# A change to a kernel

A Trainium2 kernel in raw Bass. Each change is traced through the code before it is run; then its result is given, and at the end why.

## The inputs

From the reference program:

~~~python
D_MODEL = 1024
BATCH = 1
SEQ = 256
DEPTH = 2
HEAD_DIM = 64
NSA_HEADS = 6
NSA_KV_GROUPS = 2
NSA_REP = NSA_HEADS // NSA_KV_GROUPS
N_BRANCH = 3
CMP_LEN = 32
CMP_STRIDE = 16
CMP_HIDDEN = 2 * HEAD_DIM
SEL_BLOCK = 64
SEL_TOP_N = 16
WINDOW = 512
NSA_Q_BLOCK = 32
MLA_HEADS = 5
MLA_Q_RANK = 256
MLA_KV_RANK = 128
MLA_NOPE_DIM = 64
MLA_ROPE_DIM = 32
MLA_V_DIM = 64
ATTN_Q_BLOCK = 128
RET_HEADS = 5
RET_CHUNK = 128
ROPE_THETA = 500000.0
PARTIAL_ROPE_DIM = HEAD_DIM // 4
RET_THETA = 10000.0
D_FF = 4 * D_MODEL
NORM_EPS = 1e-6
NEG_INF = -1e30
FORCE_SCORE = 1e9
NSA_Q_W = NSA_HEADS * HEAD_DIM
NSA_KV_W = NSA_KV_GROUPS * HEAD_DIM
NSA_GATE_W = NSA_HEADS * N_BRANCH
MLA_OUT_W = MLA_HEADS * MLA_V_DIM
RET_W = RET_HEADS * HEAD_DIM
MIX_WIDTH = NSA_Q_W + MLA_OUT_W + RET_W
IN_SIZES = (NSA_Q_W, NSA_KV_W, NSA_KV_W, NSA_KV_W, NSA_KV_W, NSA_KV_W, NSA_KV_W, NSA_GATE_W,
            MLA_Q_RANK, MLA_KV_RANK, MLA_ROPE_DIM, RET_W, RET_W, RET_W, RET_W)
CTX_LEN = 256
def setup_inputs(seed=0):
    out = dict(first_inputs(seed))
    for name, value in second_inputs(seed + 1).items():
        if name != "x":
            out[name + "_2"] = value
    return out
def setup_inputs(seed=0):
    import zlib
    import numpy as np
    out = dict(_drawn_inputs(seed))
    spreads = {}
    factors = {'ln1_gain': 2.784,
     'cmp_pos_k': 8.0,
     'mla_q_norm': 8.0,
     'mla_kv_norm': 8.0,
     'ret_gn_gain': 6.633,
     'final_gain': 2.807,
     'ctx_2': 3.464,
     'ab_b_ada_2': 8.0,
     'ab_norm_g_2': 8.0,
     'ab_conv_b_2': 8.0,
     'ab_ln_g_2': 8.0,
     'ab_ln_b_2': 8.0,
     'ab_q_norm_g_2': 8.0,
     'ab_k_norm_g_2': 8.0,
     'cd_b_ada_2': 8.0,
     'cd_norm_g_2': 7.008,
     'cd_rpb_2': 8.0}
    for name, (base, spread) in spreads.items():
        noise = np.random.default_rng([zlib.crc32(name.encode()), seed]).standard_normal(out[name].shape)
        drawn = base * np.exp(spread * noise) if base else spread * noise
        out[name] = __import__('jax').numpy.asarray(drawn.astype(out[name].dtype))
    for name, factor in factors.items():
        out[name] = (out[name] * factor).astype(out[name].dtype)
    return out
~~~

## The kernel

This version passes the check below. Parts that the changes do not touch are left out, as marked.

~~~python
from contextlib import ExitStack, contextmanager
import numpy as np
import concourse.bass as bass
from concourse import mybir
F32 = mybir.dt.float32
F32R = mybir.dt.float32r
I32 = mybir.dt.int32
ALU = mybir.AluOpType
ACT = mybir.ActivationFunctionType
AX = mybir.AxisListType
P = 128
D = 1024
KC = D // P
SEQ = 256
TT = SEQ // P
DEPTH = 2
DFF = 4 * D
# ... lines 18 to 23 stand in the diff
PART = SLAB // 4
PARTS = 3
ROW_RSTD = 56
AHEAD = 2
BANK = 512
NSA_H, NSA_G, NSA_R = 6, 2, 3
MLA_H, MLA_NOPE, MLA_PE, MLA_QK = 5, 64, 32, 96
RET_H = 5
Q0, KCMP0, KSLC0, KWIN0 = 0, 384, 512, 640
# ... lines 33 to 37 left out
NSA_PAIRS = ((0, 3), (1, 4), (2, 5))
N_CMP = (SEQ - 32) // 16 + 1
# ... lines 40 to 42 left out
AB_VAL0, AB_GATE0, AB_Q0, AB_K0, AB_V0, AB_Z0, AB_N = 0, 512, 1024, 1536, 1664, 1792, 2816
B_HEADS, B_KV = 8, 2
# ... lines 45 to 47 left out
CD_F0, CD_Q0, CD_K0, CD_V0, CD_Z0, CD_N = 0, 512, 1024, 1536, 2048, 3072
D_HEADS, C_GROUPS = 8, 4
GRID_W, ROWS, N_DR, N_DC = 64, 4, 7, 31
# ... lines 51 to 56 left out
COL_GROUPS, GROUP_COLS = 4, 32
# ... lines 58 to 65 left out
        self.engine, self.done, self.n = engine, done, 0
# ... lines 67 to 74 left out
    for key, name, at, n in uses:
# ... lines 76 to 92 left out
def build_program(nc, dram, out):
    plan, first, first_part = slab_plan()
    with ExitStack() as ctx:
# ... lines 96 to 101 left out
        ident = sbuf("ident", [P, P])
# ... lines 103 to 114 left out
        col_mask = sbuf("col_mask", [P, GRID_W])
        onehot = sbuf("onehot", [N_DC, 2 * GRID_W - 1])
        rpb = sbuf("rpb", [N_DC, 2, D_HEADS * N_DR])
        banks = ctx.enter_context(nc.psum_tensor("banks", [P, 8, BANK], F32))
# ... lines 119 to 125 left out
        padded = ctx.enter_context(nc.semaphore("padded"))
# ... lines 127 to 172 left out
        def multiply(dst, left, right, first_one, last_one, shares_bank=False):
# ... lines 174 to 178 left out
        def adapt_products(pe, layer, s, bank, signal=True):
# ... lines 180 to 211 left out
        def accumulate(dst, pairs):
            n = len(pairs)
            for i, (lhsT, rhs) in enumerate(pairs):
                mm = nc.tensor.matmul(dst, lhsT, rhs, start=(i == 0), stop=(i == n - 1))
            return mm
# ... lines 217 to 329 left out
                def _(sp):
                    load_behind(sp, key, n_slabs)
                @block.gpsimd
                def _(pool):
                    norm["gpsimd"](pool)
# ... lines 335 to 357 left out
                def _(dve):
                    norm["vector"](dve)
                    for q in range(4 * n_slabs):
                        split_own(split_lo, dve, key, q)
                    split_ahead(split_lo, dve, key)
        def multiply_slab(pe, key, s, hidden, width, tiles, norm=None):
            hi, lo = hidden
            for q in range(4):
# ... lines 366 to 370 left out
                for kk in range(2):
                    k = 2 * q + kk
                    for t in tiles:
                        cols = slice(t * P, (t + 1) * P)
                        mm = multiply(banks[:, 4 * (s % 2) + t, 0:width], (hi[:, k, cols], lo[:, k, cols]),
                                      (wh[:, kk, 0:width], wl[:, kk, 0:width]), k == 0, k == KC - 1)
# ... lines 377 to 389 stand in the diff
                        if g >= 8:
                            pe.wait_ge((copied0, copied1)[g % 2], (g - 8) // 2 + 1)
                        for j, src in enumerate(blocks):
                            w = src.shape[-1]
                            mm = nc.tensor.transpose(banks[0:w, g % 8, j * P:(j + 1) * P], src, ident[:])
# ... lines 395 to 402 stand in the diff
                            for copy in copies:
                                last = copy(nc.vector, banks[:, g % 8, :])
# ... lines 405 to 412 stand in the diff
                            for copy in copies:
                                last = copy(nc.scalar, banks[:, g % 8, :])
                            last.then_inc(copied1, 1)
        def copy_out(engine, dst, src, scale=None, bias=None):
# ... lines 417 to 423 left out
        def out_project(key, turned_y, tiles, gates=None):
            with stage("gated") as (gated,), nc.Block() as block:
                @block.sync
                def _(sp):
                    load_behind(sp, key, 2)
                @block.tensor
                def _(pe):
                    for s in range(2):
                        multiply_slab(pe, key, s, turned_y, BANK, tiles)
                @block.scalar
                def _(act):
                    for q in range(8):
                        split_own(split_hi, act, key, q)
                    split_ahead(split_hi, act, key)
                @block.vector
                def _(dve):
                    def add_products(s):
                        cols = slice(s * BANK, (s + 1) * BANK)
                        products_done(dve, key, s)
                        if gates is not None:
                            for t in tiles:
                                nc.vector.tensor_tensor(mixed[:, t, cols], banks[:, 4 * s + t, :],
                                                        gates[t // 2][:, cols], ALU.mult).then_inc(gated, 1)
# ... lines 447 to 457 left out
                    add_products(1)
# ... lines 459 to 465 stand in the diff
                       "turned_copied", "values_ready", "weighed", "dve_step", "aside_step") as (
# ... lines 467 to 470 left out
                def _(pe):
# ... lines 472 to 485 stand in the diff
                            pe.wait_ge(turned_copied, i - 1)
                        for c in range(units[i]["width"] // P):
                            mm = nc.tensor.transpose(banks[:, T + i % 2, c * P:(c + 1) * P],
                                                     probs[:, i % 3, c * P:(c + 1) * P], ident[:])
# ... lines 490 to 504 stand in the diff
# ... lines 505 to 507 left out
                def _(dve):
                    noted = [0]
                    def note(instruction):
                        noted[0] += 1
                        instruction.then_inc(dve_step, 1)
                        return noted[0]
# ... lines 514 to 561 stand in the diff
# ... lines 562 to 564 left out
                def _(act):
                    def exponential(i):
                        act.wait_ge(max_ready, i + 1)
                        if i >= 3:
# ... lines 569 to 578 stand in the diff
# ... lines 579 to 582 left out
                        nc.scalar.copy(probsT[:, i % 2, 0:w], banks[:, T + i % 2, 0:w]).then_inc(turned_copied, 1)
# ... lines 584 to 590 left out
        def rope_steps(dve, step, v, cos, sin, half, temps):
            T, H = v.shape[1], v.shape[2]
# ... lines 593 to 606 left out
        def first_block():
# ... lines 608 to 614 stand in the diff
                gn_gain = sb("gn_gain", [P, RET_H * HD])
                cosT, sinT = sb("cosT", [P, TT, ROPE_N]), sb("sinT", [P, TT, ROPE_N])
                nmax, total, inverse = (sb(n, [P, 6, 2]) for n in ("nmax", "total", "inverse"))
                k2 = sb("k2", [P, 2, NSA_G, P])
                flat = sb("flat", [P, 2, CMP_LP, GROUP_COLS])
                kcT, vc = sb("kcT", [P, N_CMP]), sb("vc", [N_CMP, NSA_G, HD])
                branch = sb("branch", [P, 2, TT * 18])
# ... lines 622 to 629 stand in the diff
                    latents = sb2("latents", [P, 3, SEQ])
# ... lines 631 to 641 stand in the diff
# ... lines 642 to 649 left out
                    units = []
# ... lines 651 to 662 stand in the diff
                            causal, plain_weigh(NSA_H * HD + h * HD, (0, 1))))
# ... lines 664 to 671 left out
                with nc.Block() as block:
                    @block.sync
                    def _(sp):
                        for t in range(TT):
                            sp.dma_start(x[:, t, :], dram["x"][:, t, :]).then_inc(x_here, 16)
                        sp.dma_start(ident[:], dram["ident"]).then_inc(tables_here, 16)
                        sp.dma_start(feats[:], dram["feats"]).then_inc(tables_here, 16)
                    @block.gpsimd
                    def _(pool):
                        nc.gpsimd.memset(minus_half[:], -0.5)
                        nc.gpsimd.memset(flat[:], 0.0)
                        nc.gpsimd.memset(cond_pad, 0.0).then_inc(padded, 1)
# ... lines 684 to 692 left out
                def find_angles(dve, step, angles_ready):
# ... lines 694 to 714 left out
# ... lines 715 to 726 stand in the diff
                    ln1, ln2, qn, kvn = f[:, 0:8], f[:, 8:16], f[:, 16:18], f[:, 18:19]
# ... lines 728 to 745 left out
        def scope(layer):
# ... lines 747 to 755 stand in the diff
                return nc.vector.scalar_tensor_tensor(out=here, in0=product, scalar=inverse, in1=here,
                                                      op0=ALU.mult, op1=ALU.add)
            return weigh
        def plain_weigh(column, tiles):
            def weigh(r, product, inverse):
                return nc.vector.tensor_scalar(mixed[:, tiles[r], column:column + HD], product, inverse, None, ALU.mult)
            return weigh
        def project_and_prepare(layer, hidden, widths, proj, four, cosT, sinT, gn_gain, branch, find_angles,
# ... lines 764 to 766 left out
            with stage("evacuated", "dve_step", "pool_step", "sums_ready", "rstd_ready", "tanh_ready", "gain_here",
# ... lines 768 to 820 left out
                def _(dve):
# ... lines 822 to 861 left out
# ... lines 862 to 886 stand in the diff
                                              bank[0:HD, :].rearrange("p (b s) -> p b s", b=2))]))
# ... lines 888 to 894 left out
            def latent(dst, c0, scale):
                return lambda engine, bank: copy_out(engine, dst, bank[:, c0:c0 + SEQ], scale)
# ... lines 897 to 903 stand in the diff
# ... lines 904 to 909 left out
            with stage("dve_step", "flat_ready", "partial_ready", "hidden_ready", "inner_ready", "tanh_ready",
# ... lines 911 to 914 left out
                def _(sp):
                    for i in range(first["cmp_k", layer], first["adapt1", layer]):
                        load_half(sp, i + SLOTS)
# ... lines 918 to 958 left out
                def _(dve):
# ... lines 960 to 990 left out
                    a, b = ROPE_M
                    rope(dve, step, q4[:, :, :, MLA_NOPE:MLA_QK], cosT[:, :, a:b], sinT[:, :, a:b], b - a, temps)
                    dve.wait_ge(cmp_ready, 1)
                    nc.vector.tensor_scalar(kcT[:], banks[:, 0, 384:384 + N_CMP], 0.5, None, ALU.mult)
                    nc.vector.tensor_scalar(vc[:, :, :].rearrange("p g d -> p (g d)"), banks[0:N_CMP, 0, 0:P], 0.5,
                                            None, ALU.mult)
                    if layer:
                        keep_adapted(dve, layer, 0, 7)
                @block.scalar
                def _(act):
                    nc.scalar.activation(scratch_ret(), proj[:, 0:TT, RG0:RG0 + RET_H * HD], ACT.Tanh,
                                         scale=0.5).then_inc(ret_tanh_ready, 1)
# ... lines 1003 to 1019 left out
        def compressed_attention(layer, fT, kcT, vc, cmp_add, cmp_keep, branch, four):
            N = NSA_H * TT
# ... lines 1022 to 1027 left out
            def table(m):
                return m[:, :].rearrange("p (t n) -> p t n", t=TT)[:, :, 0:N_CMP].unsqueeze(1).broadcast_to(
                    [P, NSA_H, TT, N_CMP])
            def turned(j):
                return pT[:, j * P:(j + 1) * P]
            with stage("scores_ready", "dve_step", "shifted", "exp_ready", "probs_ready", "probs_turned", "copied",
# ... lines 1034 to 1037 left out
                def _(sp):
                    load_behind(sp, ("adapt1", layer), 2)
# ... lines 1040 to 1059 left out
                def _(dve):
                    step = InOrder(dve, dve_step)
# ... lines 1062 to 1071 stand in the diff
                                            ALU.subtract).then_inc(shifted, 1)
# ... lines 1073 to 1080 left out
                    nc.vector.tensor_copy(pT[:, 0:3 * BANK].rearrange("p (b n) -> p b n", b=3),
                                          banks[0:N_CMP, 1:4, :]).then_inc(copied, 1)
# ... lines 1083 to 1099 left out
        def retain(layer, proj, fT, decay, gn_gain, four):
# ... lines 1101 to 1103 left out
            N = TT * RET_H
# ... lines 1105 to 1111 left out
                def _(sp):
                    load_behind(sp, ("adapt3", layer), 3)
                @block.scalar
                def _(act):
                    if layer == 0:
                        for s, bank in ((3, 7), (4, 0), (5, 1)):
                            keep_adapted(act, layer, s, bank)
# ... lines 1119 to 1164 left out
                def _(pool):
                    step = InOrder(pool, pool_step)
                    pool.wait_ge(sums_ready, 1)
                    step(nc.gpsimd.tensor_scalar(rstd[:, 0:N], sums[:, 16:16 + N], 1.0 / HD, EPS, ALU.mult, ALU.add))
                    nc.gpsimd.tensor_tensor(rstd[:, 0:N], rstd[:, 0:N], minus_half[:, 0:N], ALU.pow).then_inc(rstd_ready, 1)
# ... lines 1170 to 1183 left out
                def _(act):
                    for g in range(n_groups):
                        act.wait_ge(turned, g + 1)
                        nc.scalar.copy(hi[:, g * per:(g + 1) * per, 0:T * P],
                                       banks[:, g, :].rearrange("p (k s) -> p k s", k=per)).then_inc(high_ready, 1)
# ... lines 1189 to 1206 left out
                def _(sp):
                    if layer == DEPTH - 1:
                        load_const(sp, x[:, TT:2 * TT, :], dram["ctx"])
                    load_behind(sp, key, 2 * FFN_GROUPS)
                    sp.wait_ge(loaded, n_loaded[0])
                @block.gpsimd
                def _(pool):
                    norm["gpsimd"](pool)
# ... lines 1215 to 1296 left out
                def _(pe):
                    if not store:
                        turn_conditions(pe, turned)
# ... lines 1300 to 1308 left out
                def _(act):
                    nc.scalar.activation(mixed[:, 1, :], x[:, 1, :], ACT.Square,
                                         accum_out=sums[:, 1:2]).then_inc(squares_summed, 1)
# ... lines 1312 to 1329 left out
        def second_block():
            with ExitStack() as local:
                def sb(name, shape, dt=F32):
                    return local.enter_context(nc.sbuf_tensor(name, shape, dt))
# ... lines 1334 to 1338 left out
                with scope("ab") as sb2:
# ... lines 1340 to 1344 left out
                    with scope("ab") as sb3:
                        hidden = [sb3(n, [P, KC, 2 * SEQ], F32R) for n in ("h_hi", "h_lo")]
                        project_and_convolve("ab_in", hidden, proj, uT, conv_w, conv_b, head_gains, axial,
# ... lines 1348 to 1372 stand in the diff
                               lambda done: convolution_taps(uT, conv_w, conv_b, TAPS_WITH_SLABS, None, done, None))
# ... lines 1374 to 1380 left out
                with scope("cd") as sb2:
                    proj = sb2("proj", [P, 4, CD_N])
                    with scope("cd") as sb3:
                        hidden = [sb3(n, [P, KC, 2 * SEQ], F32R) for n in ("h_hi", "h_lo")]
# ... lines 1385 to 1391 stand in the diff
                    def bias_of(t, h, n=1):
                        i = t * D_HEADS + h
                        c0 = (CD_F0, CD_Z0)[i // 8] + (i % 4) * SEQ
                        return proj[:, 2 + i // 4 % 2, c0:c0 + n * SEQ]
                    with scope("cd_fourier") as sb3:
                        fgT = sb3("fgT", [P, C_GROUPS, SEQ])
# ... lines 1398 to 1407 stand in the diff
                                               bank.rearrange("p (k s) -> p k s", k=2))]))
# ... lines 1409 to 1424 stand in the diff
                with scope("cd_out") as sb2:
# ... lines 1426 to 1428 left out
        def turn_conditions(pe, turned):
# ... lines 1430 to 1432 left out
            mm.then_inc(turned, 1)
        def add_biases(dve, turned, ada_ready):
            dve.wait_ge(turned, 1)
# ... lines 1436 to 1473 left out
        def project_and_convolve(key, hidden, proj, uT, conv_w, conv_b, head_gains, axial,
# ... lines 1475 to 1479 left out
            H = B_HEADS + B_KV
            HEADS_A_PART = 8
            with stage("evacuated", "tanh_ready", "glu_ready", "glu_turned", "uT_ready", "zeroed", "tap_done",
# ... lines 1483 to 1498 left out
                def _(pool):
# ... lines 1500 to 1502 left out
                    pool.wait_ge(sums_ready, 4 * H)
# ... lines 1504 to 1510 stand in the diff
# ... lines 1511 to 1579 left out
                def _(pe):
                    spread_gates(pe, 0, 2, rows_ready)
# ... lines 1582 to 1593 left out
                def _(act):
                    copy_gates(act, 2, rows_ready)
                @block.vector
                def _(dve):
                    step = InOrder(dve, dve_step)
                    scale_heads(nc.vector, step, slice(0, 2))
                    rope(dve, step, qk[:, 0:TT, :, :], axial[:, 0, :, :], axial[:, 1, :, :], HD // 2, temps)
                @block.gpsimd
                def _(pool):
                    scale_heads(nc.gpsimd, InOrder(pool, pool_step), slice(2, 4))
# ... lines 1604 to 1611 left out
                def _(sp):
                    sp.dma_start(ln_rows[:], dram["rows"][:, 0:2 * BANK].broadcast_to([P, 2 * BANK])
                                 ).then_inc(rows_here, 16)
# ... lines 1615 to 1679 left out
                def _(act):
                    for t in range(T):
                        nc.scalar.activation(tanh_z[:, t, :], proj[:, t, z0:z0 + D], ACT.Tanh,
                                             scale=0.5).then_inc(tanh_ready, 1)
                    copy_gates(act, 1, rows_ready)
                @block.tensor
                def _(pe):
                    spread_gates(pe, 1, 1, rows_ready)
# ... lines 1688 to 1705 left out
                def _(sp):
                    for dst, name in ((wf, "w_fourier"), (dft_c, "dft_c"), (dft_t, "dft_t")):
                        sp.dma_start(dst[:], dram[name]).then_inc(tables_here, 16)
# ... lines 1709 to 1745 left out
                def _(act):
                    for b in range(C_GROUPS // 2):
                        act.wait_ge(tokens_ready, 2 * b + 2)
                        nc.scalar.copy(frT[:, 2 * b:2 * b + 2, :],
                                       banks[:, 4 + b, :].rearrange("p (g s) -> p g s", g=2)).then_inc(tokens_copied, 1)
# ... lines 1751 to 1758 left out
        def add_window(dve, bias_of, half, bank0):
            table = banks[:, bank0:bank0 + 4, 0:8 * 56].rearrange("p b (j h r) -> p r h b j", j=8, h=D_HEADS)
            b = slice(4 * half, 4 * half + 4)
            mask = col_mask[:].rearrange("p (b j) -> p b j", j=8)[:, b, :].unsqueeze(1).broadcast_to([P, 4, 4, 8])
            for t in range(TT):
# ... lines 1764 to 1771 stand in the diff
# ... lines 1772 to 1786 left out
    cols = [c for pair in NSA_PAIRS for h in pair for c in range(h * HD, (h + 1) * HD)]
# ... lines 1788 to 1791 left out
    per = MLA_NOPE + HD
# ... lines 1793 to 1823 left out
    t["col_mask"] = np.tile(np.where(ok, 0.0, NEG), (2, 1))
# ... lines 1825 to 1827 left out
    cols = list(range(AB_Q0))
# ... lines 1829 to 1831 left out
    for kv in range(B_KV):
# ... lines 1833 to 1860 left out
    for to, of in (("ab_ada", "ab_w_ada_2"), ("ab_out", "ab_w_out_2"), ("cd_ada", "cd_w_ada_2"),
                   ("cd_in", "cd_w_in_2"), ("cd_out", "cd_w_out_2")):
# ... lines 1863 to 1886 left out
~~~

## The check

Each version is built for the chip and then run in the instruction-level simulator with its race detector on. The run must end, and the outputs must be finite and agree with the reference within bounds. A version can fail by a data race, a semaphore race, a deadlock, NaN or inf, wrong values, a read of memory that it has not written, or a refusal by the build. The simulator fills memory that was never written with NaN and refuses most reads of bytes that still belong to an earlier tile.

## Change 1, to the kernel above

~~~diff
--- before.py
+++ after.py
@@ -18,6 +18,7 @@
 HD = 64
 EPS = 1e-6
 NEG = -1e30
+FAR = 3e38
 SLAB = 4096
 HALF = SLAB // 2
 SLOTS = 5
@@ -377,13 +378,8 @@
                 mm.then_inc(part_used, 1)
         def products_done(engine, key, s):
             engine.wait_ge(part_used, first_part[key] + 4 * (s + 1))
-        def transpose_groups(groups, padded=None):
-            with stage("turned", "copied0", "copied1", "cleared") as (turned, copied0, copied1, cleared), \
-                    nc.Block() as block:
-                @block.gpsimd
-                def _(pool):
-                    if padded is not None:
-                        nc.gpsimd.memset(padded[:], 0.0).then_inc(cleared, 1)
+        def transpose_groups(groups):
+            with stage("turned", "copied0", "copied1") as (turned, copied0, copied1), nc.Block() as block:
                 @block.tensor
                 def _(pe):
                     for g, (blocks, _) in enumerate(groups):
@@ -395,8 +391,6 @@
                         mm.then_inc(turned, 1)
                 @block.vector
                 def _(dve):
-                    if padded is not None:
-                        dve.wait_ge(cleared, 1)
                     for g, (_, copies) in enumerate(groups):
                         if g % 2 == 0:
                             dve.wait_ge(turned, g + 1)
@@ -405,8 +399,6 @@
                             last.then_inc(copied0, 1)
                 @block.scalar
                 def _(act):
-                    if padded is not None:
-                        act.wait_ge(cleared, 1)
                     for g, (_, copies) in enumerate(groups):
                         if g % 2 == 1:
                             act.wait_ge(turned, g + 1)
@@ -459,7 +451,7 @@
         def attend(units, buffers, aside=None):
             probs, probsT, nmax, total, inverse = buffers
             n_units = len(units)
-            S, T, O = 0, 3, 5
+            S, T, O = 0, 4, 6
             TURN, VALUES, WEIGH = 2, 4, 5
             SUMS = 6
             with stage("scores_ready", "max_ready", "probs_ready", "probs_turned",
@@ -472,14 +464,14 @@
                     def scores(i):
                         if i >= 3:
                             pe.wait_ge(probs_ready, i - 2)
-                        causal = units[i].get("causal")
-                        if causal is not None:
-                            nc.tensor.matmul(banks[:, S + i % 3, 0:3 * P], causal[0], causal[1], start=True, stop=False,
-                                             skip_group_check=True)
-                        for qT, kT, c0, n, _ in units[i]["rows"]:
-                            mm = nc.tensor.matmul(banks[:, S + i % 3, c0:c0 + n], qT, kT, start=causal is None,
-                                                  stop=True, skip_group_check=causal is not None)
-                        mm.then_inc(scores_ready, 1)
+                        pair = range(i, min(i + 2, n_units))
+                        n_rows = len(units[i]["rows"])
+                        for r in range(n_rows):
+                            for u in pair:
+                                qT, kT, c0, n, _, _ = units[u]["rows"][r]
+                                mm = nc.tensor.matmul(banks[:, S + u % 4, c0:c0 + n], qT, kT, start=True, stop=True)
+                                if r == n_rows - 1:
+                                    mm.then_inc(scores_ready, 1)
                     def turn(i):
                         pe.wait_ge(probs_ready, i + 1)
                         if i >= 2:
@@ -490,15 +482,15 @@
                         mm.then_inc(probs_turned, 1)
                     def values(i):
                         pe.wait_ge(turned_copied, i + 1)
-                        if i >= 3:
-                            pe.wait_ge(weighed, i - 2)
-                        for r, (_, _, c0, n, vs) in enumerate(units[i]["rows"]):
-                            mm = accumulate(banks[:, O + i % 3, r * HD:(r + 1) * HD],
+                        if i >= 2:
+                            pe.wait_ge(weighed, i - 1)
+                        for r, (_, _, c0, n, vs, _) in enumerate(units[i]["rows"]):
+                            mm = accumulate(banks[:, O + i % 2, r * HD:(r + 1) * HD],
                                             [(probsT[:, i % 2, c0 + c * P:c0 + (c + 1) * P], v)
                                              for c, v in enumerate(vs)])
                         mm.then_inc(values_ready, 1)
                     for i in range(n_units + VALUES):
-                        if i < n_units:
+                        if i < n_units and i % 2 == 0:
                             scores(i)
                         if TURN <= i < n_units + TURN:
                             turn(i - TURN)
@@ -514,48 +506,43 @@
                     def step_both(i, w):
                         unit = units[i] if i < n_units else None
                         done = units[w] if w >= 0 else None
-                        src = banks[:, S + i % 3, :]
-                        masked = None
+                        gates = None if done is None else done.get("gates")
+                        src = banks[:, S + i % 4, :]
                         if unit is not None:
                             dve.wait_ge(scores_ready, i + 1)
-                            if unit["mask"] is not None:
-                                m = src[:, 0:unit["mask"].free_size()]
-                                masked = note(nc.vector.scalar_tensor_tensor(
-                                    out=m, in0=m, scalar=unit["scale"], in1=unit["mask"], op0=ALU.mult, op1=ALU.add))
                         if done is not None:
                             R = len(done["rows"])
+                            here = inverse[:, w % 3, 0:R]
                             dve.wait_ge(probs_ready, w + 1)
-                            inverted = note(nc.vector.reciprocal(inverse[:, w % 3, 0:R], total[:, w % SUMS, 0:R]))
+                            inverted = note(nc.vector.reciprocal(here, total[:, w % SUMS, 0:R]))
                         if unit is not None:
-                            if masked:
-                                dve.wait_ge(dve_step, masked)
-                            if done is not None and done.get("gates") is not None:
-                                row_max(i, unit, src, 0)
-                                dve.wait_ge(dve_step, inverted)
-                                for r in range(R):
-                                    here = inverse[:, w % 3, r:r + 1]
-                                    inverted = note(nc.vector.tensor_tensor(here, here, done["gates"][r], ALU.mult))
-                                last = row_max(i, unit, src, 1)
-                            else:
-                                for r in range(len(unit["rows"])):
-                                    last = row_max(i, unit, src, r)
+                            last = row_max(i, unit, src, 0)
+                        if gates is not None:
+                            dve.wait_ge(dve_step, inverted)
+                            inverted = note(nc.vector.tensor_tensor(here, here, gates, ALU.mult))
+                        if unit is not None:
+                            for r in range(1, len(unit["rows"])):
+                                last = row_max(i, unit, src, r)
                             last.then_inc(max_ready, 1)
-                        elif done is not None and done.get("gates") is not None:
-                            dve.wait_ge(dve_step, inverted)
-                            for r in range(R):
-                                here = inverse[:, w % 3, r:r + 1]
-                                inverted = note(nc.vector.tensor_tensor(here, here, done["gates"][r], ALU.mult))
                         if done is not None:
                             dve.wait_ge(dve_step, inverted)
                             dve.wait_ge(values_ready, w + 1)
                             for r in range(R):
-                                last = done["weigh"](r, banks[:, O + w % 3, r * HD:(r + 1) * HD],
+                                last = done["weigh"](r, banks[:, O + w % 2, r * HD:(r + 1) * HD],
                                                      inverse[:, w % 3, r:r + 1])
                             last.then_inc(weighed, 1)
                     def row_max(i, unit, src, r):
-                        _, _, c0, n, _ = unit["rows"][r]
-                        return nc.vector.tensor_reduce(nmax[:, i % 3, r:r + 1], src[:, c0:c0 + n], AX.X, ALU.max,
-                                                       negate=True)
+                        _, _, c0, n, _, mask = unit["rows"][r]
+                        least = nmax[:, i % 3, r:r + 1]
+                        if mask is None:
+                            return nc.vector.tensor_reduce(least, src[:, c0:c0 + n], AX.X, ALU.min)
+                        m, so_far = mask.free_size(), FAR
+                        if m < n:
+                            so_far = nmax[:, i % 3, r + 1:r + 2]
+                            dve.wait_ge(dve_step, note(nc.vector.tensor_reduce(so_far, src[:, c0 + m:c0 + n], AX.X,
+                                                                               ALU.min)))
+                        here = src[:, c0:c0 + m]
+                        return nc.vector.tensor_tensor_reduce(here, here, mask, 1.0, so_far, ALU.add, ALU.min, least)
                     more = iter(()) if aside is None else aside(aside_step)
                     for i in range(n_units + WEIGH):
                         step_both(i, i - WEIGH)
@@ -569,10 +556,10 @@
                             act.wait_ge(probs_turned, i - 2)
                         if i >= SUMS:
                             act.wait_ge(weighed, i - SUMS + 1)
-                        src = banks[:, S + i % 3, :]
-                        for r, (_, _, c0, n, _) in enumerate(units[i]["rows"]):
+                        src = banks[:, S + i % 4, :]
+                        for r, (_, _, c0, n, _, _) in enumerate(units[i]["rows"]):
                             last = nc.scalar.activation(probs[:, i % 3, c0:c0 + n], src[:, c0:c0 + n], ACT.Exp,
-                                                        bias=nmax[:, i % 3, r:r + 1],
+                                                        scale=-1.0, bias=nmax[:, i % 3, r:r + 1],
                                                         accum_out=total[:, i % SUMS, r:r + 1])
                         last.then_inc(probs_ready, 1)
                     def copy_turned(i):
@@ -608,7 +595,7 @@
             with ExitStack() as local:
                 def sb(name, shape, dt=F32):
                     return local.enter_context(nc.sbuf_tensor(name, shape, dt))
-                causal = (sb("causal_ident", [P, P], F32R)[:], sb("causal_mask", [P, 3 * P], F32R)[:])
+                causal = sb("causal_mask", [P, 3 * P])[:]
                 cmp_add = sb("cmp_add", [P, TT * 16])
                 cmp_keep = sb("cmp_keep", [P, TT * 16])
                 feats = sb("feats", [P, DEPTH, 51])
@@ -622,8 +609,7 @@
                 decay = sb("decay", [P, RET_H, 3 * P])
                 scratch = mixed[:, 2:4, :].rearrange("p a b -> p (a b)")
                 def mixers(layer, sb2, proj, qn, kvn, pos_of):
-                    fT = sb2("fT", [P, 9, SEQ])
-                    k_padded = sb2("k_padded", [P, 2, NSA_G, SEQ])
+                    fT = sb2("fT", [P, 11, SEQ])
                     mqT, mkT = (sb2(n, [MLA_QK, MLA_H, SEQ]) for n in ("mqT", "mkT"))
                     mla_q, mla_k = (sb2(n, [P, TT, MLA_H * MLA_QK]) for n in ("mla_q", "mla_k"))
                     mla_v = sb2("mla_v", [P, TT, MLA_H * HD])
@@ -631,11 +617,11 @@
                     probs, probsT = sb2("probs", [P, 3, 3 * P]), sb2("probsT", [P, 2, 3 * P])
                     four = sb2("four", [P, 4, 640])
                     temps = [four[:, i, :] for i in range(4)]
-                    transpose_heads(proj, fT, k_padded, k2, latents, qn, kvn)
+                    transpose_heads(proj, fT, k2, latents, qn, kvn)
                     small_products(layer, proj, latents, k2, flat, pos_of, kcT, vc, mla_q, mla_k, mla_v,
                                    cosT, sinT, four)
                     groups = []
-                    for src, dst, scale in ((mla_q, mqT, MLA_QK ** -0.5), (mla_k, mkT, None)):
+                    for src, dst, scale in ((mla_q, mqT, -MLA_QK ** -0.5), (mla_k, mkT, None)):
                         for h0 in range(0, MLA_H, 2):
                             hs = range(h0, min(h0 + 2, MLA_H))
                             blocks = [src[:, t, h * MLA_QK:(h + 1) * MLA_QK] for h in hs for t in range(TT)]
@@ -651,12 +637,13 @@
                     for b, v0 in enumerate((VSLC0, VWIN0)):
                         for pair in range(3):
                             for g in range(NSA_G):
+                                lanes = slice(g * HD, (g + 1) * HD)
                                 units.append(causal_unit(
-                                    fT[:, pair, :], k_padded[:, b, g, :],
+                                    fT[lanes, pair, :], fT[lanes, 9 + b, :],
                                     [proj[:, t, v0 + g * HD:v0 + (g + 1) * HD] for t in range(TT)],
                                     causal, add_weigh(NSA_PAIRS[pair][g] * HD),
-                                    [branch[:, 0, t * 18 + NSA_PAIRS[pair][g] * 3 + b + 1:
-                                            t * 18 + NSA_PAIRS[pair][g] * 3 + b + 2] for t in range(TT)]))
+                                    branch[:, 0, :].rearrange("p (t n) -> p t n", t=TT)[
+                                        :, :, NSA_PAIRS[pair][g] * 3 + b + 1]))
                     for h in range(MLA_H):
                         units.append(causal_unit(
                             mqT[:, h, :], mkT[:, h, :], [mla_v[:, t, h * HD:(h + 1) * HD] for t in range(TT)],
@@ -715,12 +702,10 @@
                     yield
                     nc.vector.tensor_scalar(quarter, quarter, np.pi / 2, None, ALU.add).then_inc(angles_ready, 1)
                     yield
-                    nc.vector.tensor_copy(causal[0], ident[:])
-                    yield
                     nc.vector.tensor_reduce(select[:], ident[:].rearrange("p (j n) -> p n j", j=COL_GROUPS),
                                             AX.X, ALU.add)
                     yield
-                    nc.vector.tensor_copy(causal[1], mask_here)
+                    nc.vector.tensor_scalar(causal, mask_here, -1.0, None, ALU.mult)
                     yield
                 for layer in range(DEPTH):
                     f = feats[:, layer, :]
@@ -747,9 +732,9 @@
             with ExitStack() as local:
                 yield lambda name, shape, dt=F32: local.enter_context(nc.sbuf_tensor(f"{name}_{layer}", shape, dt))
         def causal_unit(qT, kT, vs, causal, weigh, gates=None):
-            return {"rows": [(qT[:, 0:P], kT[:, 0:P], 0, P, vs[0:1]),
-                             (qT[:, P:2 * P], kT[:, 0:2 * P], P, 2 * P, vs)],
-                    "width": 3 * P, "mask": None, "causal": causal, "weigh": weigh, "gates": gates}
+            return {"rows": [(qT[:, 0:P], kT[:, 0:P], 0, P, vs[0:1], causal[:, 0:P]),
+                             (qT[:, P:2 * P], kT[:, 0:2 * P], P, 2 * P, vs, causal[:, P:3 * P])],
+                    "width": 3 * P, "weigh": weigh, "gates": gates}
         def add_weigh(column):
             def weigh(t, product, inverse):
                 here = mixed[:, t, column:column + HD]
@@ -862,25 +847,21 @@
                     advance(more)
         def scratch_ret():
             return mixed[:, 0:TT, 704:704 + RET_H * HD]
-        def transpose_heads(proj, fT, k_padded, k2, latents, qn, kvn):
+        def transpose_heads(proj, fT, k2, latents, qn, kvn):
             def cols(c0, w):
                 return [proj[:, t, c0:c0 + w] for t in range(TT)]
-            def pad_keys(branch, parity):
-                lanes = slice(parity * HD, (parity + 1) * HD)
-                return lambda engine, bank: copy_out(engine, k_padded[lanes, branch, parity, :],
-                                                     bank[lanes, branch * SEQ:(branch + 1) * SEQ])
             def to_fT(b, scales=(None, None)):
                 if scales[0] == scales[1]:
                     return [lambda engine, bank: copy_out(engine, fT[:, b:b + 2, :],
                                                           bank.rearrange("p (b s) -> p b s", b=2), scales[0])]
                 return [lambda engine, bank, i=i: copy_out(engine, fT[:, b + i, :], bank[:, i * SEQ:(i + 1) * SEQ],
                                                            scales[i]) for i in range(2)]
-            q_scale = HD ** -0.5
+            q_scale = -HD ** -0.5
             order = [Q0, Q0 + P, Q0 + 2 * P, KSLC0, KWIN0, RQ0, RQ0 + P, RK0, RK0 + P]
             order[3:5] = []
             groups = [(cols(order[b], P) + cols(order[b + 1], P), to_fT(b, scales))
                       for b, scales in ((0, (q_scale, q_scale)), (2, (q_scale, None)), (4, (None, None)))]
-            groups.append((cols(KSLC0, P) + cols(KWIN0, P), [pad_keys(b, g) for b in range(2) for g in range(2)]))
+            groups.append((cols(KSLC0, P) + cols(KWIN0, P), to_fT(9)))
             groups.append((cols(order[6], P), [lambda engine, bank: copy_out(engine, fT[:, 6, :], bank[:, 0:SEQ])]))
             groups.append((cols(RQ0 + 2 * P, HD) + cols(RK0 + 2 * P, HD), [
                 lambda engine, bank: copy_out(engine, fT[0:HD, 7:9, :],
@@ -897,7 +878,7 @@
             groups.append((cols(CQ0, P) + cols(CQ0 + P, P),
                            [latent(latents[:, 0, :], 0, qn[:, 0:1]), latent(latents[:, 1, :], SEQ, qn[:, 1:2])]))
             groups.append((cols(CKV0, P), [latent(latents[:, 2, :], 0, kvn)]))
-            transpose_groups(groups, k_padded)
+            transpose_groups(groups)
         def small_products(layer, proj, latents, k2, flat, pos_of, kcT, vc, mla_q, mla_k, mla_v, cosT, sinT, four):
             h_w1, h_small = [first[name, layer] for name in ("cmp_k", "cmp_v")], first["small", layer]
             w1 = [ring[:, h % SLOTS, :].rearrange("p (l h) -> p l h", l=CMP_LP) for h in h_w1]
@@ -1062,10 +1043,10 @@
                     dve.wait_ge(scores_ready, 1)
                     for g in range(NSA_G):
                         pairs = slice(g * NSA_H // NSA_G, (g + 1) * NSA_H // NSA_G)
-                        last = nc.vector.tensor_tensor(
-                            s4[:, pairs, :, :],
-                            banks[:, 7 * g, 0:NG * N_CMP].rearrange("p (a t n) -> p a t n", t=TT, n=N_CMP),
-                            table(cmp_add)[:, pairs, :, :], ALU.add)
+                        last = nc.vector.scalar_tensor_tensor(
+                            out=s4[:, pairs, :, :],
+                            in0=banks[:, 7 * g, 0:NG * N_CMP].rearrange("p (a t n) -> p a t n", t=TT, n=N_CMP),
+                            scalar=-1.0, in1=table(cmp_add)[:, pairs, :, :], op0=ALU.mult, op1=ALU.add)
                     step(last)
                     step(nc.vector.tensor_reduce(sums[:, 0:N], s, AX.X, ALU.max))
                     nc.vector.tensor_tensor(s, s, sums[:, 0:N].unsqueeze(2).broadcast_to([P, N, N_CMP]),
@@ -1348,25 +1329,24 @@
                                              ((0, 1, 2, 3), sc[0], sh[0]))
                     with scope("ab_heads") as sb3:
                         prepare_axial_heads(proj, head_gains, axial, sb3("four", [P, 4 * 640]))
-                    hT = sb2("heads_T", [P, 4, 2 * SEQ])
-                    k_padded = sb2("k_padded", [P, B_KV, 2 * SEQ])
-                    groups = [([proj[:, t, AB_Q0 + i * P:AB_Q0 + (i + 1) * P] for t in range(4)],
-                               [lambda engine, bank, i=i: copy_out(engine, hT[:, i, :], bank)]) for i in range(4)]
-                    groups.append(([proj[:, t, AB_K0:AB_K0 + P] for t in range(4)],
-                                   [lambda engine, bank, kv=kv: copy_out(engine, k_padded[kv * HD:(kv + 1) * HD, kv, :],
-                                                                         bank[kv * HD:(kv + 1) * HD, :])
-                                    for kv in range(B_KV)]))
-                    transpose_groups(groups, k_padded)
+                    hT = sb2("heads_T", [P, 5, 2 * SEQ])
+                    transpose_groups([([proj[:, t, AB_Q0 + i * P:AB_Q0 + (i + 1) * P] for t in range(4)],
+                                       [lambda engine, bank, i=i: copy_out(engine, hT[:, i, :], bank)])
+                                      for i in range(5)])
                     units = []
-                    for h in range(B_HEADS):
-                        kv, i = h // 4, h % 4
-                        vs = [proj[:, t, AB_V0 + kv * HD:AB_V0 + (kv + 1) * HD] for t in range(4)]
+                    for i in range(B_HEADS // 2):
+                        lanes = [slice(kv * HD, (kv + 1) * HD) for kv in range(B_KV)]
+                        heads = [i + kv * B_HEADS // 2 for kv in range(B_KV)]
+                        vs = [[proj[:, t, AB_V0 + kv * HD:AB_V0 + (kv + 1) * HD] for t in range(4)]
+                              for kv in range(B_KV)]
                         for t in range(TT):
-                            units.append({"rows": [(hT[:, i, t * P:(t + 1) * P], k_padded[:, kv, :], 0, BANK, vs)],
-                                          "width": BANK, "mask": None, "weigh": plain_weigh(BANK + h * HD, (t,))})
-                        units.append({"rows": [(hT[:, i, t * P:(t + 1) * P], k_padded[:, kv, SEQ:2 * SEQ],
-                                                (t - 2) * SEQ, SEQ, vs[2:4]) for t in (2, 3)],
-                                      "width": BANK, "mask": None, "weigh": plain_weigh(BANK + h * HD, (2, 3))})
+                            for kv, (l, h) in enumerate(zip(lanes, heads)):
+                                units.append({"rows": [(hT[l, i, t * P:(t + 1) * P], hT[l, 4, :], 0, BANK, vs[kv], None)],
+                                              "width": BANK, "weigh": plain_weigh(BANK + h * HD, (t,))})
+                        for kv, (l, h) in enumerate(zip(lanes, heads)):
+                            units.append({"rows": [(hT[l, i, t * P:(t + 1) * P], hT[l, 4, SEQ:2 * SEQ],
+                                                    (t - 2) * SEQ, SEQ, vs[kv][2:4], None) for t in (2, 3)],
+                                          "width": BANK, "weigh": plain_weigh(BANK + h * HD, (2, 3))})
                     ln_rows = sb2("ln_rows", [P, 2 * BANK])
                     with scope("ab_attend") as sb3:
                         attend(units, (sb3("probs", [P, 3, BANK]), sb3("probsT", [P, 2, BANK])) + sums2,
@@ -1385,7 +1365,7 @@
                         project("cd_in", hidden, [BANK] * 6, [own, own, both, both, own, own], proj,
                                 (both, sc[1], sh[1]))
                     kT = sb2("kT", [P, 4, 2 * SEQ])
-                    q_padded = sb2("q_padded", [P, D_HEADS // 2, 2, SEQ])
+                    qT = sb2("qT", [P, D_HEADS // 2, SEQ])
                     wf = sb2("wf", [P, C_GROUPS, P])
                     dft_c = sb2("dft_c", [P, 2 * P])
                     dft_t = sb2("dft_t", [P, 2, TT, SEQ])
@@ -1398,10 +1378,9 @@
                         groups = []
                         for i in (0, 2):
                             groups.append(([proj[:, t, CD_Q0 + k * P:CD_Q0 + (k + 1) * P] for k in (i, i + 1) for t in own],
-                                           [lambda engine, bank, i=i, g=g: copy_out(
-                                               engine, q_padded[g * HD:(g + 1) * HD, i:i + 2, g, :],
-                                               bank[g * HD:(g + 1) * HD, :].rearrange("p (k s) -> p k s", k=2),
-                                               HD ** -0.5) for g in range(2)]))
+                                           [lambda engine, bank, i=i: copy_out(
+                                               engine, qT[:, i:i + 2, :],
+                                               bank.rearrange("p (k s) -> p k s", k=2), -HD ** -0.5)]))
                             groups.append(([proj[:, t, CD_F0 + k * P:CD_F0 + (k + 1) * P] for k in (i, i + 1) for t in own],
                                            [lambda engine, bank, i=i: copy_out(
                                                engine, fgT[:, i:i + 2, :],
@@ -1409,16 +1388,17 @@
                         for i in range(4):
                             groups.append(([proj[:, t, CD_K0 + i * P:CD_K0 + (i + 1) * P] for t in both],
                                            [lambda engine, bank, i=i: copy_out(engine, kT[:, i, :], bank)]))
-                        transpose_groups(groups, q_padded)
+                        transpose_groups(groups)
                         fourier_and_bias(fgT, wf, dft_c, dft_t, sb3, bias_of)
                     units = []
-                    for h in range(D_HEADS):
-                        vs = [proj[:, t, CD_V0 + h * HD:CD_V0 + (h + 1) * HD] for t in both]
+                    for k in range(D_HEADS // 2):
                         for t in own:
-                            units.append({"rows": [(q_padded[:, h // 2, h % 2, t * P:(t + 1) * P], kT[:, h // 2, :],
-                                                    0, BANK, vs)],
-                                          "width": BANK, "scale": 1.0, "mask": bias_of(t, h),
-                                          "weigh": plain_weigh(BANK + h * HD, (t,))})
+                            for h in (2 * k, 2 * k + 1):
+                                lanes = slice(h % 2 * HD, (h % 2 + 1) * HD)
+                                vs = [proj[:, t2, CD_V0 + h * HD:CD_V0 + (h + 1) * HD] for t2 in both]
+                                units.append({"rows": [(qT[lanes, k, t * P:(t + 1) * P], kT[lanes, k, :], 0, BANK, vs,
+                                                        bias_of(t, h))],
+                                              "width": BANK, "weigh": plain_weigh(BANK + h * HD, (t,))})
                     with scope("cd_attend") as sb3:
                         attend(units, (sb3("probs", [P, 3, BANK]), sb3("probsT", [P, 2, BANK])) + sums2)
                     gate_by_z(proj, 2, CD_Z0)
@@ -1504,7 +1484,7 @@
                     step(nc.gpsimd.tensor_scalar(rstd[:, 0:4 * H], sums[:, 0:4 * H], 1.0 / HD, EPS, ALU.mult, ALU.add))
                     step(nc.gpsimd.tensor_tensor(rstd[:, 0:4 * H], rstd[:, 0:4 * H], minus_half[:, 0:4 * H], ALU.pow))
                     q = rstd[:, 0:4 * H].rearrange("p (t h) -> p t h", t=4)[:, :, 0:B_HEADS]
-                    nc.gpsimd.tensor_scalar(q, q, HD ** -0.5, None, ALU.mult)
+                    nc.gpsimd.tensor_scalar(q, q, -HD ** -0.5, None, ALU.mult)
                 @block.tensor
                 def _(pe):
                     norm["tensor"](pe)
@@ -1764,8 +1744,9 @@
                 for h0 in (0, 4):
                     four = bias_of(t, h0, 4).rearrange("p (h r b j) -> p h r b j", h=4, r=ROWS, b=8)
                     for rk in range(ROWS):
-                        last = nc.vector.tensor_tensor(four[:, :, rk, b, :], table[:, rk - 2 * t + 3, h0:h0 + 4, :, :],
-                                                       mask, ALU.add)
+                        last = nc.vector.scalar_tensor_tensor(
+                            out=four[:, :, rk, b, :], in0=table[:, rk - 2 * t + 3, h0:h0 + 4, :, :], scalar=-1.0,
+                            in1=mask, op0=ALU.mult, op1=ALU.subtract)
             return last
         first_block()
         final_norm(dram["final_gain"], False)
~~~

### Trace

1. The hunks, in order.
- `FAR = 3e38` is a new constant.
- `transpose_groups` loses `padded`, the `cleared` semaphore, the Pool memset and both waits on it.
- `attend`: score banks become 0-3 (`S + u % 4`), T is 4-5, O is 6-7. `scores` issues two units at a time. `values` waits one unit later. Each row carries its own mask. `step_both` and `row_max` are rewritten around a minimum. The exponential uses `scale=-1.0`.
- `first_block`: `causal` becomes one [P, 384] F32 buffer. `fT` grows to 11 blocks and `k_padded` goes. MLA's q scale is negated, gates become a [P, 2] view, and the mask is stored negated.
- `causal_unit`, `transpose_heads`: masks go into the rows. q is negated and the keys go to `fT[:, 9:11]`.
- `compressed_attention`: the products are multiplied by -1.
- `second_block`: `heads_T` gets five blocks and `qT` replaces `q_padded`. Units are ordered in pairs on lanes 0-63 and 64-127.
- The q scale on Pool is negated. `add_window` writes the negated bias.

2. Removal of `padded`. The waits that go with it are `dve.wait_ge(cleared, 1)` and `act.wait_ge(cleared, 1)`, both deleted along with the stage name. All three callers that passed the argument drop it. Does any product still need the zeros? Contractions now take 64 lanes of both operands: `fT[lanes, pair, :]` with `fT[lanes, 9 + b, :]`, `hT[l, i, ...]` with `hT[l, 4, ...]`, and `qT[lanes, k, ...]` with `kT[lanes, k, :]`. Nothing reads padding, so this closes.

3. Who writes the new keys? `to_fT(9)` has equal scales, so it copies 512 columns into `fT[:, 9:11, :]`: KSLC at block 9 and KWIN at block 10, matching `b` = 0, 1. In `ab`, AB_Q0 + 4*128 = 1536 = AB_K0, so `i = 4` is the key block. Closed.

4. Signs. q is negated, so a score bank holds -s. The stored mask is -mask, so the sum is -(s + mask) and its minimum is -max. `exp(-1 * src + least)` gives exp(s + mask - max). The window bias is `-table - mask`, the same negation. Compressed attention restores +s with -1.0. The values are consistent.

5. PSUM banks. The pair (0, 1) on lanes 0-63 and 64-127 makes different row tiles, which the Trainium skill's PSUM page says must not write one bank at the same time. Unit 0 writes bank 0 and unit 1 writes bank 1, so the concurrent matmuls have different banks. Both units of a pair have equal row counts: two in the first block (17 units, the last alone as `range(16, 17)`), one or two within `ab`'s pairs, and one in `cd`. Closed.

6. Reuse of score banks. `scores(4)` waits `probs_ready` >= 2, which means units 0 and 1 are exponentiated, and it writes banks 0 and 1. `scores(6)` waits for 4 and writes banks 2 and 3, last used by units 2 and 3. `scores(2)` needs no wait, since banks 2 and 3 are fresh. Reuse is ordered.

7. Reuse of O banks, and deadlock. `values(2)` waits `weighed` >= 1. That is set by `step_both(5, 0)`, which needs scores of unit 5 (issued at PE trip 4) and `values(0)` (trip 4). `values(2)` stands at trip 6, so progress holds. In the middle, `values(8)` at trip 12 waits `weighed` 7, from DVE step 11, whose scores were issued at trip 10. At the end, steps past `n_units` wait for no scores. No cycle appears in the printed lines.

8. `row_max` operands. `tensor_tensor_reduce(here, here, mask, 1.0, so_far, ALU.add, ALU.min, least)` has one PSUM tensor input and one SBUF input, which the one-PSUM-input rule allows. The builder's signature is not printed. In `cd`, n = 512 and m = 256, so `so_far` is column 1, written and waited through `dve_step`. In causal rows m = n, so FAR is used.

9. Reuse of `nmax`. It is still addressed `nmax[:, i % 3, r:r + 1]`, written by DVE for unit i and read by ACT as `bias=nmax[:, i % 3, r:r + 1]`. Unit 3 therefore overwrites unit 0's column. What orders DVE's write for unit 3 after ACT's read for unit 0? In the old code `scores(3)` waited `probs_ready` >= 1 and DVE waited `scores_ready` >= 4, so the order passed through PE.

10. The same chain in the new code. PE trip 0 issues units 0 and 1. Trip 1 issues nothing, since TURN is 2. Trip 2 calls `scores(2)`, where `if i >= 3` is false, and issues units 2 and 3 before `turn(0)`. So `scores_ready` reaches 4 with no wait on `probs_ready`. On DVE, `step_both(3, -2)` has `done` None, so its only cross-engine wait there is `dve.wait_ge(scores_ready, 4)`. Steps 0-2 wait only on `scores_ready` as well. DVE then writes `nmax[:, 0, ...]` while nothing makes `exponential(0)` finish first.

11. Does `max_ready` or another wait close it? `max_ready` runs from DVE to ACT, the wrong direction. In `step_both` the DVE waits on `probs_ready` only for `w = i - 5`: step 5 asks for 1, which is unit 0, while unit 5 overwrites unit 2's column. `scores(4)`, which carries unit 5, asks for 2, covering units 0 and 1 only. At unit 7, `scores(6)` asks for 4 (units 0-3) and trip 5's `turn(3)` also asks for 4, while the column belongs to unit 4. Each such odd unit is one exponential short. Even units are covered: `scores(4)` needs units 0-1, and unit 4's column was unit 1's.

12. Can an unseen line order it? The lines after the DVE loop's `step_both` call are left out, but `more` is `iter(())` where `aside` is None, as in the `cd` call, so no aside can bring a wait there. The first block's call is left out. `step_both`, `row_max` and the score loop are printed in full.

13. Remaining places. `probs[:, i % 3]` is guarded by `probs_turned` >= i - 2. `total` has six slots, guarded by `weighed`. The gate view is [P, 2] against `here` [P, 2], with `dve_step` waits between the dependent operations. SBUF changes by two blocks added against four removed in the mixers, so space falls there.

14. Weighing. Values, banks, lanes and waits for progress hold. The fault is the three-slot `nmax`, whose write-after-read order came from scores issued one at a time. Issuing pairs lets DVE write unit 3's minimum (and those of units 5, 7 and on) with no order after ACT's bias read three units earlier. The missing order exists on every schedule, and it is met first at unit 3 of an `attend` call. A race detector should report DVE's write against ACT's read in SBUF. A lesser doubt is the unprinted signature of `tensor_tensor_reduce`. The forecast is a data race.

Verdict before the run: it fails with a data race (chance of passing: 5 in 100).

### Result

The version was refused by the build.

~~~text
AssertionError: scalar_tensor_tensor: in1 lowers to [[32, 128], [0, 3], [16, 2], [1, 15]], which has 3 free dimensions of more than one element; the compiler back end takes at most two besides the partition dimension (contiguous dimensions merge: slice or rearrange the operand so that they do, or issue one scalar_tensor_tensor per outer index) (the compiler back end: "ScalarTensorTensor instruction requires 2D or 3D inputs")
  line 722, in first_block: mixers(layer, sb2, proj, qn, kvn, pos_of)
  line 635, in mixers: compressed_attention(layer, fT, kcT, vc, cmp_add, cmp_keep, branch, four)
  line 1040, in compressed_attention: @block.vector
  line 1046, in _: last = nc.vector.scalar_tensor_tensor(
~~~

## Why change 1 failed

Another version passed the same check. Against the failing version:

~~~diff
--- before.py
+++ after.py
@@ -533,12 +533,12 @@
                             last.then_inc(weighed, 1)
                     def row_max(i, unit, src, r):
                         _, _, c0, n, _, mask = unit["rows"][r]
-                        least = nmax[:, i % 3, r:r + 1]
+                        least = nmax[:, i % SUMS, r:r + 1]
                         if mask is None:
                             return nc.vector.tensor_reduce(least, src[:, c0:c0 + n], AX.X, ALU.min)
                         m, so_far = mask.free_size(), FAR
                         if m < n:
-                            so_far = nmax[:, i % 3, r + 1:r + 2]
+                            so_far = nmax[:, i % SUMS, r + 1:r + 2]
                             dve.wait_ge(dve_step, note(nc.vector.tensor_reduce(so_far, src[:, c0 + m:c0 + n], AX.X,
                                                                                ALU.min)))
                         here = src[:, c0:c0 + m]
@@ -559,7 +559,7 @@
                         src = banks[:, S + i % 4, :]
                         for r, (_, _, c0, n, _, _) in enumerate(units[i]["rows"]):
                             last = nc.scalar.activation(probs[:, i % 3, c0:c0 + n], src[:, c0:c0 + n], ACT.Exp,
-                                                        scale=-1.0, bias=nmax[:, i % 3, r:r + 1],
+                                                        scale=-1.0, bias=nmax[:, i % SUMS, r:r + 1],
                                                         accum_out=total[:, i % SUMS, r:r + 1])
                         last.then_inc(probs_ready, 1)
                     def copy_turned(i):
@@ -706,6 +706,8 @@
                                             AX.X, ALU.add)
                     yield
                     nc.vector.tensor_scalar(causal, mask_here, -1.0, None, ALU.mult)
+                    yield
+                    nc.vector.tensor_scalar(col_mask[:], col_mask[:], -1.0, None, ALU.mult)
                     yield
                 for layer in range(DEPTH):
                     f = feats[:, layer, :]
@@ -972,7 +974,7 @@
                     a, b = ROPE_M
                     rope(dve, step, q4[:, :, :, MLA_NOPE:MLA_QK], cosT[:, :, a:b], sinT[:, :, a:b], b - a, temps)
                     dve.wait_ge(cmp_ready, 1)
-                    nc.vector.tensor_scalar(kcT[:], banks[:, 0, 384:384 + N_CMP], 0.5, None, ALU.mult)
+                    nc.vector.tensor_scalar(kcT[:], banks[:, 0, 384:384 + N_CMP], -0.5, None, ALU.mult)
                     nc.vector.tensor_scalar(vc[:, :, :].rearrange("p g d -> p (g d)"), banks[0:N_CMP, 0, 0:P], 0.5,
                                             None, ALU.mult)
                     if layer:
@@ -1043,10 +1045,10 @@
                     dve.wait_ge(scores_ready, 1)
                     for g in range(NSA_G):
                         pairs = slice(g * NSA_H // NSA_G, (g + 1) * NSA_H // NSA_G)
-                        last = nc.vector.scalar_tensor_tensor(
-                            out=s4[:, pairs, :, :],
-                            in0=banks[:, 7 * g, 0:NG * N_CMP].rearrange("p (a t n) -> p a t n", t=TT, n=N_CMP),
-                            scalar=-1.0, in1=table(cmp_add)[:, pairs, :, :], op0=ALU.mult, op1=ALU.add)
+                        last = nc.vector.tensor_tensor(
+                            s4[:, pairs, :, :],
+                            banks[:, 7 * g, 0:NG * N_CMP].rearrange("p (a t n) -> p a t n", t=TT, n=N_CMP),
+                            table(cmp_add)[:, pairs, :, :], ALU.add)
                     step(last)
                     step(nc.vector.tensor_reduce(sums[:, 0:N], s, AX.X, ALU.max))
                     nc.vector.tensor_tensor(s, s, sums[:, 0:N].unsqueeze(2).broadcast_to([P, N, N_CMP]),
@@ -1744,9 +1746,8 @@
                 for h0 in (0, 4):
                     four = bias_of(t, h0, 4).rearrange("p (h r b j) -> p h r b j", h=4, r=ROWS, b=8)
                     for rk in range(ROWS):
-                        last = nc.vector.scalar_tensor_tensor(
-                            out=four[:, :, rk, b, :], in0=table[:, rk - 2 * t + 3, h0:h0 + 4, :, :], scalar=-1.0,
-                            in1=mask, op0=ALU.mult, op1=ALU.subtract)
+                        last = nc.vector.tensor_tensor(four[:, :, rk, b, :], mask,
+                                                       table[:, rk - 2 * t + 3, h0:h0 + 4, :, :], ALU.subtract)
             return last
         first_block()
         final_norm(dram["final_gain"], False)
~~~

The message names the `scalar_tensor_tensor` in `compressed_attention`. Its `in1` is `table(cmp_add)[:, pairs, :, :]`. `table` splits 32 columns into `TT` = 2 rows of 16, keeps `0:N_CMP` = 15 of each and broadcasts over heads; `pairs` takes three of them. So `in1` lowers to `[[32, 128], [0, 3], [16, 2], [1, 15]]`. The step-0 dimension cannot merge, and rows of 15 at step 16 leave a gap, so three free dimensions remain. The rule comes from the message: this instruction takes at most two besides the partition dimension. The earlier `tensor_tensor` with the same operands was accepted.

The repair goes back to `tensor_tensor` with `ALU.add` and moves the sign to `kcT`, written with `-0.5`: negated q times negated k gives +s. This cures the refusal and keeps the values.

`add_window` has the same defect (not run; the build stopped earlier). Its `in0`, `table[:, rk - 2 * t + 3, h0:h0 + 4, :, :]`, steps 7 per head, 512 per bank and 56 per j, so nothing merges. The repair issues `tensor_tensor(..., mask, table..., ALU.subtract)` on a `col_mask` negated beforehand, which yields the same negated bias.

On a chip. The build refuses this version, so no program exists and nothing reaches a chip.

The trace in hindsight. Step 4 fell short. Its signs are right, but it followed only the signs, with "Compressed attention restores +s with -1.0" for this instruction, and tacitly assumed that an instruction legal as `tensor_tensor` stays legal as `scalar_tensor_tensor`. Step 8 checked operands for `tensor_tensor_reduce` alone. The printed `table` function, `N_CMP` = 15 and `pairs` of three give the refused shape by hand; the limit itself is the message's. Step 4's sign arithmetic for the window was right, but the operand there was not lowered either.

The race of steps 9 to 12 was ranked first although a build refusal precedes any race. For units 3 and 5 its argument recounts correctly, but it was not run on this version. For unit 7 and on, steps 11 and 14 claim more than the printed lines show: before `scores(6)`, `turn(3)` and `values(1)` also wait `turned_copied` >= 2 from ACT, and the order of `copy_turned` and `exponential` on ACT is left out. The passing version does not keep the three slots. There `nmax` is indexed `i % SUMS`, six slots. For unit 6, `step_both(6, 1)` waits `probs_ready` >= 2 before `row_max`, so unit 0's bias has been read.

To carry over. When a change swaps `tensor_tensor` for `scalar_tensor_tensor`, lower every operand, merge contiguous dimensions and count the free dimensions left: by this message at most two are taken.
